# A change to a kernel

A Trainium2 kernel in raw Bass. Each change is traced through the code before it is run; then its result is given, and at the end why.

## The inputs

From the reference program:

~~~python
D_MODEL = 2048
BATCH = 1
SEQ = 256
DEPTH = 1
DEC_BATCH = 8
DEC_SEQ = 8
PAST_LEN = 2048
PAGE_SIZE = 128
N_META = 16
MIX_WIDTH = D_MODEL
GLA_WIDTH = MIX_WIDTH // 2
GLA_HEADS = 4
GLA_DV = GLA_WIDTH // GLA_HEADS
GLA_DK = GLA_DV // 2
GLA_KEY_WIDTH = GLA_HEADS * GLA_DK
GLA_RANK = 16
GLA_GATE_NORM = 16.0
GLA_CHUNK = 64
S5_WIDTH = MIX_WIDTH - GLA_WIDTH
S5_GROUP = 16
S5_GROUPS = S5_WIDTH // S5_GROUP
S5_STATE = 64
N_GROUPS = 4
EXPERTS_PER_GROUP = 8
N_EXPERTS = N_GROUPS * EXPERTS_PER_GROUP
EXPERT_HIDDEN = D_MODEL // 4
TOP_K = 2
EXPERT_BLOCK = 128
EPS = 1e-6
IN_COLS = 2 * GLA_KEY_WIDTH + 2 * GLA_WIDTH + GLA_RANK + S5_WIDTH
kernel_name = 'hymba_gla_s5_hmoe_step'
~~~

The reference program's inputs, by name, type and shape:

~~~text
x_prompt: float32 [1, 256, 2048]
x_sample: float32 [8, 8, 2048]
state_gla: float32 [1, 8, 4, 128, 256]
state_s5_re: float32 [1, 8, 64, 64]
state_s5_im: float32 [1, 8, 64, 64]
meta: float32 [16, 2048]
g_mix: float32 [1, 2048]
w_in: float32 [1, 2048, 4112]
w_gk2: float32 [1, 16, 512]
b_gk: float32 [1, 512]
g_gla: float32 [1, 4, 256]
lam_re: float32 [1, 64, 64]
lam_im: float32 [1, 64, 64]
log_dt: float32 [1, 64]
s5_b_re: float32 [1, 64, 64, 16]
s5_b_im: float32 [1, 64, 64, 16]
s5_c_re: float32 [1, 64, 16, 64]
s5_c_im: float32 [1, 64, 16, 64]
d_skip: float32 [1, 64, 16]
w_glu: float32 [1, 1024, 1024]
b_glu: float32 [1, 1024]
w_out: float32 [1, 2048, 2048]
g_ffn: float32 [1, 2048]
w_rg: float32 [1, 2048, 4]
b_rg: float32 [1, 4]
w_re: float32 [1, 4, 2048, 8]
b_re: float32 [1, 4, 8]
w_gate: float32 [1, 32, 2048, 512]
w_up: float32 [1, 32, 2048, 512]
w_down: float32 [1, 32, 512, 2048]
g_final: float32 [2048]
~~~

## The kernel

This version passes the check below. Parts that the changes do not touch are left out, as marked.

~~~python
import math
from contextlib import ExitStack
import concourse.bass as bass
from concourse import mybir
F32 = mybir.dt.float32
I32 = mybir.dt.int32
U32 = mybir.dt.uint32
BF16 = mybir.dt.bfloat16
ALU = mybir.AluOpType
ACT = mybir.ActivationFunctionType
AX = mybir.AxisListType
D = 2048
KT = D // 128
N_META, SEQ, NSEQ, DSEQ = 16, 256, 8, 8
NPRE = N_META + SEQ
NS = NSEQ * DSEQ
T = NPRE + NS
TO = SEQ + NS
XT_ROWS = T // 3
XW = 256
H, DK, DV = 4, 128, 256
# ... lines 22 to 24 left out
LC = 4
NCK, NPC, NCO, MC = T // LC, NPRE // LC, TO // LC, N_META // LC
# ... lines 27 to 32 left out
SPC = CL // DSEQ
NG, EPG, NE, HID = 4, 8, 32, 512
CAP = 32
EPR = 4
SLOTS = EPR * CAP
# ... lines 38 to 40 left out
GPAD = 8
NL = GPAD + NE
# ... lines 43 to 50 left out
NO_ROW = 4096
# ... lines 52 to 70 left out
        self.eng, self.sem, self.n = eng, sem, 0
# ... lines 72 to 74 left out
    def sync(self):
        if self.n:
            self.eng.wait_ge(self.sem, self.n)
class Region:
    def __init__(self, arena, start, size):
        self.arena, self.at, self.end = arena, start, start + size
    def take(self, *shape, parts=128):
        n = int(math.prod(shape))
        a = self.arena[0:parts, self.at:self.at + n]
        self.at += n
        assert self.at <= self.end, (self.at, self.end)
        if len(shape) == 1:
            return a
        names = "abcd"[:len(shape)]
        return a.rearrange(f"p ({' '.join(names)}) -> p {' '.join(names)}", **dict(zip(names[1:], shape[1:])))
# ... lines 90 to 94 left out
def build(nc, A):
    ctx = ExitStack()
    with ctx:
        def sem(name):
            return ctx.enter_context(nc.semaphore(name))
        arena = ctx.enter_context(nc.sbuf_tensor("arena", [128, ARENA], F32))
        ps = ctx.enter_context(nc.psum_tensor("ps", [128, 8, 512], F32))
        SIZE_A, SIZE_B, SIZE_C, SIZE_D = 24576, 8192, 5120, 12288
        at_b = SIZE_A
        at_c = at_b + SIZE_B
        at_d = at_c + SIZE_C
# ... lines 106 to 143 left out
        wpiece = [r.take(2048) for _ in range(12)]
        ring = [arena[:, at_b + 4096 * i:at_b + 4096 * (i + 1)] for i in range(2)]
        r = Region(arena, at_b, SIZE_B)
# ... lines 147 to 153 stand in the diff
        hsel, gfinX = r.take(512), r.take(512)
        xrow0 = Region(arena, at_c + D, D).take(D)
        yq = Region(arena, at_c + D, 512).take(512)
        xcol, wrow, wq, rowf, rowc = r.take(1), r.take(1), r.take(1), r.take(1), r.take(1)
        row_p, row_s = r.take(1).bitcast(I32), r.take(1).bitcast(I32)
# ... lines 159 to 165 left out
        xrow = r.take(D)
        diag = Region(arena, r.at - D, D).take(3, 4, 128)
        rt = Region(arena, at_b + SIZE_B - 1024, 1024)
        mixT = Region(arena, at_c, SIZE_C).take(16, TO)
        r = Region(arena, at_c, SIZE_C)
# ... lines 171 to 176 stand in the diff
        b_ld = r.take(2, NJ * GC)
        prm = r.take(21, NJ)
        r = Region(arena, at_c + 8 * TO, 8 * TO)
# ... lines 180 to 195 left out
        S = r.take(H, DV)
# ... lines 197 to 208 left out
        r = Region(arena, at_d, 2816)
        P1, P2, Gs = r.take(2, T), r.take(2, T), r.take(2, T)
        kts = r.take(512)
# ... lines 212 to 217 stand in the diff
        hmask = r.take(H)
        hsmask = r.take(H * SPC)
        gmix = r.take(KT)
# ... lines 221 to 226 left out
        at_x2 = r.at
# ... lines 228 to 234 left out
        gfin = Region(arena, at_x2, 2688).take(D)
        hlT = Region(arena, at_x2, 2688).take(6, 128)
        r = Region(arena, at_x2 + D, 640)
# ... lines 238 to 244 stand in the diff
        slotpi = r.take(1).bitcast(I32)
        ovexp = r.take(EPR * NOP).bitcast(I32)
        novf = r.take(1).bitcast(I32)
# ... lines 248 to 253 left out
        Lg = r.take(3, NL)
# ... lines 255 to 264 left out
        novb = r.take(NE)
# ... lines 266 to 272 stand in the diff
        x_loaded = [sem(f"x_loaded{t}") for t in range(3)]
# ... lines 274 to 277 left out
        s_stored, states_stored = sem("s_stored"), sem("states_stored")
# ... lines 279 to 331 left out
        stores = sem("stores")
        y_stored = sem("y_stored")
        hl_turned = sem("hl_turned")
        hl_copied = sem("hl_copied")
        res_loaded = sem("res_loaded")
        wout_done = sem("wout_done")
        h_added = sem("h_added")
        ffn_loaded = sem("ffn_loaded")
        wr_ready = sem("wr_ready")
        h_ss = sem("h_ss")
        h_rstd = sem("h_rstd")
        hn_ready = sem("hn_ready")
        hn_turned = sem("hn_turned")
        hnT_ready = sem("hnT_ready")
        logits_done = sem("logits_done")
# ... lines 347 to 353 left out
        piece_loaded = [sem(f"piece_loaded{i}") for i in range(12)]
        weights_used = sem("weights_used")
        p_step, p_half = sem("p_step"), sem("p_half")
        p_ready = sem("p_ready")
        x_turned = sem("x_turned")
        hn_stored = sem("hn_stored")
        xrow_cleared = sem("xrow_cleared")
        rows_named, row_known, rows_loaded = sem("rows_named"), sem("row_known"), sem("rows_loaded")
# ... lines 362 to 366 left out
        out_a, out_b = sem("out_a"), sem("out_b")
# ... lines 368 to 373 left out
        gains_loaded = sem("gains_loaded")
        spread_copied = sem("spread_copied")
        small_done = sem("small_done")
# ... lines 377 to 383 stand in the diff
        rowf_ready = sem("rowf_ready")
# ... lines 385 to 395 left out
        TR = [128, 128, 64]
# ... lines 397 to 408 left out
        hn_rows = nc.dram_tensor("hn_rows", (TO, D), F32, kind="Internal").ap()
# ... lines 410 to 415 left out
        def _(sp):
# ... lines 417 to 420 left out
            def load_chunk(n):
                kind, i = CHUNKS[n]
                if n >= 2:
                    k0, i0 = CHUNKS[n - 2]
                    if k0 == "out":
                        sp.wait_ge(wout_done, 3 * (i0 + 1))
# ... lines 427 to 458 left out
            for r_, name in enumerate(("state_s5_re", "state_s5_im")):
                src = A[name][0].rearrange("b (j g) p -> (b j) (g p)", g=2)
                for m in range(2):
                    sp.dma_start(st_ld[:, 2 * r_ + m, :], src[128 * m:128 * m + 128, :]).then_inc(c_loaded, 16)
            for r_, name in enumerate(("s5_c_re", "s5_c_im")):
                src = A[name][0].rearrange("(c g) x p -> (g x) c p", g=8)
                sp.dma_start(c_ld[:, r_], src).then_inc(c_loaded, 16)
            load_chunk(1)
            for r_, name in enumerate(("s5_b_re", "s5_b_im")):
                src = A[name][0].rearrange("(j g) p c -> (g p) j c", g=2)
                sp.dma_start(b_ld[:, r_, :].rearrange("p (j c) -> p j c", c=GC), src).then_inc(s5_loaded, 16)
            sp.wait_ge(masks_made, 1)
            for x in range(4):
                sp.dma_start(wgk[32 * x:32 * x + RANK], A["w_gk2"][0]).then_inc(small_loaded, 16)
            sp.dma_start(wa[:, :, 0:RANK], w_in[:, :, OFF_A:OFF_A + RANK]).then_inc(small_loaded, 16)
            for n in range(2, CIDX[("out", 2)]):
                load_chunk(n)
                if n == CIDX[("r", 3)]:
                    sp.wait_ge(h_used, NB)
# ... lines 478 to 480 left out
                if n == CIDX[("glu", 2)]:
                    sp.wait_ge(proj_done, TIDX[("glu", 0)])
# ... lines 483 to 485 left out
            def expert_weights(e, first, pieces, fine=False):
                step = 1 if fine else 2
                for j in pieces[::step]:
                    if j < 8:
                        name, at = ("w_gate", "w_up")[j // 2 % 2], 2 * (j // 4) + j % 2
                        src, used = A[name][0].rearrange("e (p k) n -> e p (k n)", k=KT), 4 * (j // 4) + 2 * (j % 2) + 2
                    else:
                        src, at, used = A["w_down"][0].rearrange("e (p k) n -> e p (k n)", k=4), j - 8, j + 1
                    if not fine:
                        used += 2 if j < 8 else 1
                    if first is not None:
                        sp.wait_ge(weights_used, 12 * first + (used - 12))
                    sp.dma_start(arena[:, 2048 * j:2048 * (j + step)],
                                 src[bass.ds(e, 1), :, 2048 * at:2048 * (at + step)].rearrange("e p n -> (e p) n"))\
                        .then_inc(piece_loaded[j], 16)
            sp.wait_ge(st_added, 2 * st_count(NCH))
            sp.dma_start(A["new_gla_prompt"][0, 0].rearrange("h k v -> k h v"), S).then_inc(s_stored, 16)
# ... lines 503 to 508 stand in the diff
                    sp.wait_ge(mix_gla, 2 * (NCH - 1))
# ... lines 510 to 517 stand in the diff
            n_over = sp.value_load(novf[0:1, 0:1], min_val=0, max_val=NOP)
            with sp.Fori(0, NOP) as o:
                with sp.If(n_over > o):
                    for i in range(EPR):
                        e = sp.value_load(ovexp[0:1, bass.ds(EPR * o + i, 1)], min_val=0, max_val=NE - 1)
# ... lines 523 to 528 left out
            for t in range(3):
                sp.wait_ge(fin_ready, t + 1)
                sp.dma_start(outs[t], hn[0:TR[t], t, :]).then_inc(y_stored, 16)
            sp.wait_ge(y_scattered, 32)
        @block.gpsimd
        def _(pool):
# ... lines 535 to 543 left out
            keep(ident, [[1, 128]], 0, -1).then_inc(ident_made, 1)
# ... lines 545 to 656 left out
            def cols(tab, a, b):
# ... lines 658 to 701 left out
            pool.dma_start(Wr[:, :, 0:NG], A["w_rg"][0].rearrange("(k p) g -> p k g", p=128)).then_inc(ffn_loaded, 16)
            for g_ in range(NG):
                pool.dma_start(Wr[:, :, GPAD + EPG * g_:GPAD + EPG * g_ + EPG],
                               A["w_re"][0, g_].rearrange("(k p) e -> p k e", p=128)).then_inc(ffn_loaded, 16)
            pool.wait_ge(ffn_loaded, (1 + NG) * 16)
            gp.memset(Wr[:, :, NG:GPAD], 0.0).then_inc(wr_ready, 1)
            pool.wait_ge(wr_ready, 1)
            gp.tensor_tensor(Wr, Wr, bc(gT2.unsqueeze(2), 2, NL), ALU.mult).then_inc(wr_ready, 1)
            pool.wait_ge(hl_copied, 2)
            for r_, name in enumerate(("re", "im")):
                pool.dma_start(A[f"new_s5_{name}_prompt"].rearrange("l b (j g) p -> (l b j) (g p)", g=2),
                               hlT[0:NJ, 3 * r_, :]).then_inc(stores, 16)
                dst = A[f"new_s5_{name}_sample"].rearrange("l b (j g) p -> (l b j) (g p)", g=2)
                for m in range(2):
                    pool.dma_start(dst[128 * m:128 * m + 128, :], hlT[:, 3 * r_ + 1 + m, :]).then_inc(stores, 16)
            pool.wait_ge(st_added, 2 * st_count(NCH))
            pool.wait_ge(mix_s5, 8)
            pool.wait_ge(s_stored, 16)
            pool.dma_start(hrow[:, 0, :], A["x_prompt"][0, 0:128, :]).then_inc(res_loaded, 16)
            pool.dma_start(hrow[:, 1, :], A["x_prompt"][0, 128:256, :]).then_inc(res_loaded, 16)
            pool.dma_start(hrow[0:NS, 2, :], A["x_sample"].rearrange("b t d -> (b t) d")).then_inc(res_loaded, 16)
            pool.wait_ge(stores, 6 * 16)
            pool.dma_start(gT, A["g_ffn"][0].rearrange("(p k) -> p k", k=KT)).then_inc(gains_loaded, 16)
            pool.dma_start(br[:, 0:NG], A["b_rg"].broadcast_to([128, NG])).then_inc(gains_loaded, 16)
# ... lines 726 to 733 stand in the diff
            st(gp.memset(Lg, 0.0))
            st(gp.memset(ssum, 1.0))
            st(gp.iota(sloti, pattern=[[1, SLOTS]], base=0, channel_multiplier=0))
            st(gp.iota(slotpi, pattern=[[0, 1]], base=0, channel_multiplier=1))
            st(gp.iota(toki, pattern=[[-128, 3]], base=NO_ROW, channel_multiplier=-1))
# ... lines 739 to 742 left out
            st.sync()
            st(gp.tensor_copy(iota32, iota32i))
# ... lines 745 to 751 stand in the diff
                st(gp.tensor_tensor(fold2[:, x], ident[:, 2 * CAP * x:2 * CAP * x + CAP],
                                    ident[:, 2 * CAP * x + CAP:2 * CAP * x + 2 * CAP], ALU.add))
            st(gp.tensor_copy(slotL.rearrange("p (x s) -> p x s", x=4), bc(sloti[:, SLOTS - CAP:SLOTS].unsqueeze(1), 1, 4)))
            st(gp.tensor_scalar(slotq, slotp, float(SLOTS * (NROUND - 1)), None, ALU.add))
            st(gp.tensor_tensor(x4h, hmask, iota32[:, 0:EPR], ALU.mult))
            st.sync()
            st(gp.tensor_scalar(slotL, slotL, float(SLOTS * (NROUND - 1)), None, ALU.add))
# ... lines 759 to 761 left out
            st.sync()
# ... lines 763 to 777 stand in the diff
                                    bounds_check=TO - 1, oob_is_err=False).then_inc(rows_loaded, 16)
            pool.wait_ge(spread_done, 2)
            gp.memset(xrow, 0.0).then_inc(xrow_cleared, 1)
            pool.wait_ge(xrow_cleared, 2)
            for m in range(1, NROUND):
                pool.wait_ge(row_known, m + 1)
                pool.wait_ge(rows_loaded, 16 * m)
                pool.wait_ge(x_turned, 4 * m)
                pool.indirect_dma_start(out=xrow, out_offset=None, in_=hn_rows,
                                        in_offset=bass.IndirectOffsetOnAxis(ap=rowid, axis=0),
                                        bounds_check=TO - 1, oob_is_err=False).then_inc(rows_loaded, 16)
# ... lines 789 to 791 left out
            pool.indirect_dma_start(out=A["y_prompt"].rearrange("b t (x d) -> (b t x) d", x=4),
                                    out_offset=bass.IndirectOffsetOnAxis(ap=row_p, axis=0), in_=yq, in_offset=None,
                                    bounds_check=4 * SEQ - 1, oob_is_err=False).then_inc(y_scattered, 16)
            pool.indirect_dma_start(out=A["y_sample"].rearrange("b t (x d) -> (b t x) d", x=4),
                                    out_offset=bass.IndirectOffsetOnAxis(ap=row_s, axis=0), in_=yq, in_offset=None,
                                    bounds_check=4 * NS - 1, oob_is_err=False).then_inc(y_scattered, 16)
        @block.scalar
        def _(act):
            sc = nc.scalar
            st = Steps(act, act_steps)
            act.dma_start(ldt_ld, A["log_dt"][0].rearrange("(j g) -> j g", g=2)).then_inc(ldt_loaded, 16)
            for r_, name in enumerate(("lam_re", "lam_im")):
                act.dma_start(lam_ld[:, r_, :], A[name][0].rearrange("(j g) p -> j (g p)", g=2)).then_inc(lam_loaded, 16)
            act.dma_start(gmix, A["g_mix"][0].rearrange("(p k) -> p k", k=KT)).then_inc(gmix_loaded, 16)
# ... lines 806 to 880 left out
            def evacuate(p):
# ... lines 882 to 894 left out
                elif kind in "qkv":
                    if kind == "v" and i == 0:
                        act.wait_ge(xn_turned, 12)
                    if kind == "q":
                        sc.activation(qT[:, 1:, i, :], src[:, 0:TO].rearrange("p (c i) -> p c i", i=CL), ACT.Copy,
                                      scale=DK ** -0.5).then_inc(proj_read, 1)
# ... lines 901 to 948 left out
            def scale_o(chunks):
                for c in chunks:
                    sc.activation(o_all[:, c, :], o_all[:, c, :], ACT.Copy, scale=gss[:, 16 + c:17 + c]).then_inc(o_scaled, 1)
# ... lines 952 to 988 left out
            for i in range(2):
                act.wait_ge(hl_turned, i + 1)
# ... lines 991 to 996 stand in the diff
                    if 3 * i + t:
                        act.wait_ge(h_ss, 3 * i + t)
                    sc.activation(hjunk[0:TR[t]], hrow[0:TR[t], t, 256 * i:256 * i + 256], ACT.Square,
                                  accum_out=ssp[0:TR[t], t, i:i + 1]).then_inc(h_ss, 1)
                for k in range(2):
                    act.wait_ge(hn_turned, 2 * i + k + 1)
                    sc.activation(hT[i % 2][:, k, :], ps[:, 2 + k, 0:TO], ACT.Copy).then_inc(hnT_ready, 1)
            act.wait_ge(logits_done, 1)
# ... lines 1005 to 1016 stand in the diff
                x_ = (x4.rearrange("p t g -> p (t g)"), x1.rearrange("p t g -> p (t g)"))[i]
                sc.activation(x_, x_, ACT.Exp).then_inc(ex_out, 1)
            def expert(m, i, inputs, last=False):
                n = EPR * m + i
                if isinstance(n, int) and n == 0:
                    act.wait_ge(small_done, 1)
                act.wait_ge(gu_turned, n + 1)
                sc.activation(Hs, gate_up(i)[:, :, 0, :], ACT.Silu).then_inc(silu_ready, 1)
                if last:
                    return
                act.wait_ge(weights_used, 12 * (n + 1))
                if not (isinstance(m, int) and m == 0):
                    act.wait_ge(sc_done, 6 * m)
                for x in range(2):
                    sc.activation(Os[CAP * i:CAP * i + CAP, 512 * x:512 * x + 512],
                                  ps[CAP * x:CAP * x + CAP, 6 + i % 2, :], ACT.Copy).then_inc(out_a, 1)
# ... lines 1033 to 1038 stand in the diff
                expert(m, 0, None)
                expert(m, 1, None)
# ... lines 1041 to 1051 left out
            def token_root(t):
# ... lines 1053 to 1056 left out
                sc.activation(ssum[0:TR[t], 8 + t:9 + t], ssum[0:TR[t], 8 + t:9 + t], ACT.Sqrt).then_inc(fin_rstd[t], 1)
# ... lines 1058 to 1066 left out
            sc.activation(hsel, ps[:, 6, :], ACT.Copy).then_inc(hsel_copied, 1)
# ... lines 1068 to 1075 left out
        def _(dve):
# ... lines 1077 to 1222 left out
            def forward(c):
# ... lines 1224 to 1233 left out
                for r_ in range(2):
                    first = P1[:, r_].rearrange("p (q m) -> p q m", q=4)[:, :, NPC:NCK:DSEQ // LC]
# ... lines 1236 to 1361 left out
            ve.reciprocal(gss[:, 16:16 + NCH - 1], g10).then_inc(o_rstd, 1)
# ... lines 1363 to 1374 left out
            for i in range(8):
                for t in range(3):
                    dve.wait_ge(wout_done, 3 * i + t + 1)
                    if t < 2:
                        d_ = hrow[:, t, 256 * i:256 * i + 256]
                        ve.tensor_tensor(d_, d_, ps[:, OB[i % 2][t], 0:256], ALU.add).then_inc(h_added, 1)
                    else:
# ... lines 1382 to 1384 left out
                        ve.tensor_tensor(d_, d_, ps[NS:2 * NS, OB[i % 2][t], 0:128], ALU.add).then_inc(h_added, 1)
            ve.memset(xrow0, 0.0).then_inc(xrow_cleared, 1)
            dve.wait_ge(wr_ready, 3)
            dve.wait_ge(h_ss, 24)
            for t in range(3):
                st(ve.tensor_reduce(hss[0:TR[t], t:t + 1], ssp[0:TR[t], t, :], AX.X, ALU.add))
            st.sync()
            ve.tensor_scalar(hss[:, 0:3], hss[:, 0:3], 1.0 / D, EPS, ALU.mult, ALU.add).then_inc(h_rstd, 1)
# ... lines 1393 to 1399 stand in the diff
            dve.wait_ge(gains_loaded, 3 * 16)
            dve.wait_ge(wr_ready, 3)
            dve.wait_ge(h_rstd, 3)
# ... lines 1403 to 1409 stand in the diff
                st(ve.max(gmx[:, t, :], Lg[:, t, 0:GPAD]))
            st.sync()
            for t in range(3):
                st(ve.max_index(gix[:, t, :], gmx[:, t, :], Lg[:, t, 0:GPAD]))
            ve.tensor_tensor(x4, Lg[:, :, 0:NG], bc(gmx[:, :, 0:1], 2, NG), ALU.subtract).then_inc(ex_in, 1)
# ... lines 1415 to 1465 left out
            st(ve.reciprocal(ewt[:, :, 0:1], u1[2]))
# ... lines 1467 to 1473 stand in the diff
            st(ve.tensor_tensor(ov, ovc, ov, ALU.subtract))
# ... lines 1475 to 1510 left out
            def spread_copies():
                for i, dst in enumerate((slotB, ewtB)):
                    dve.wait_ge(spread_done, i + 1)
                    ve.tensor_copy(dst, ps[:, 4 + 2 * i:6 + 2 * i, 0:TO]).then_inc(spread_copied, 1)
            def way_back(m, column=slotp):
# ... lines 1516 to 1520 left out
                else:
                    dve.wait_ge(whalf, m)
                    ve.tensor_scalar(slotp, slotp, float(SLOTS), None, ALU.add).then_inc(wstep, 1)
# ... lines 1524 to 1530 left out
            def add_part(m, i, last=False):
                t, j = i // 2, i % 2
                b_ = 2 if last and j else 4
                dve.wait_ge(sc_done, 6 * m + i + 1)
                d_ = hrow[0:TR[t], t, 1024 * j:1024 * j + 1024]
                ve.tensor_tensor(d_, d_, ps[0:TR[t], b_:b_ + 2, :].rearrange("p b c -> p (b c)"), ALU.add)\
# ... lines 1537 to 1543 stand in the diff
                        select(sel)
                if back:
                    for x in range(5):
                        add_part(m - 1, x)
                dve.wait_ge(weights_used, 12 * n + 8)
# ... lines 1549 to 1555 stand in the diff
                dve.wait_ge(silu_ready, n + 1)
                ve.tensor_tensor(HT, Hs, gate_up(i)[:, :, 1, :], ALU.mult)\
# ... lines 1558 to 1568 stand in the diff
                    dve.wait_ge(sc_done, 6 * m)
# ... lines 1570 to 1584 stand in the diff
                      .then_inc((xT_a, xT_b)[i % 2], 1)
            def select(m):
                dve.wait_ge(p_ready, 3 * m)
                ve.tensor_scalar(slot, slot, float(SLOTS), None, ALU.add).then_inc(p_step, 1)
                dve.wait_ge(p_step, m)
                for t in range(3):
                    ve.tensor_scalar(Psel[:, t], slot, destf[:, t, 0:1], None, ALU.is_equal).then_inc(p_half, 1)
                dve.wait_ge(p_half, 3 * m + 3)
                for t in range(3):
# ... lines 1594 to 1603 stand in the diff
                expert(m, 2, None)
                expert(m, 3, m + 1, None, m + 2)
            expert(NROUND - 2, 0, None, NROUND - 1)
# ... lines 1607 to 1614 stand in the diff
                    expert(o + (NROUND - 1), 0, o + (NROUND - 1), None, o + (NROUND + 1))
                    for i in range(1, EPR):
                        expert(o + (NROUND - 1), i, None)
                dve.nop()
            dve.wait_ge(gains_loaded, 4 * 16)
            def last_norm(t):
                rr = slice(0, TR[t])
                x_ = ssum[rr, 8 + t:9 + t]
                dve.wait_ge(fin_rstd[t], 1)
                ve.tensor_scalar(x_, x_, 1.0 / D, EPS, ALU.mult, ALU.add).then_inc(fin_ss[t], 1)
                dve.wait_ge(fin_rstd[t], 2)
                ve.reciprocal(ssum[rr, 12 + t:13 + t], x_).then_inc(fin_ss[t], 1)
                dve.wait_ge(fin_ss[t], 2)
                ve.scalar_tensor_tensor(out=hn[rr, t, :], in0=hrow[rr, t, :], scalar=ssum[rr, 12 + t:13 + t],
                                        in1=gfin[rr], op0=ALU.mult, op1=ALU.mult).then_inc(fin_ready, 1)
# ... lines 1630 to 1636 left out
            for t in range(3):
                ve.tensor_scalar(Psel[:, t], slotL, destf[:, t, 0:1], None, ALU.is_equal).then_inc(p_half, 1)
# ... lines 1639 to 1654 left out
            ve.tensor_scalar(rowf, ps[:, 1, 0:1], -4.0, 4.0 * NO_ROW, ALU.mult, ALU.add).then_inc(rowf_ready, 1)
# ... lines 1656 to 1685 left out
        def _(pe):
# ... lines 1687 to 1786 left out
            def gla_back(c):
# ... lines 1788 to 1798 left out
                if c:
                    te.matmul(ps[:, 6, 0:DV], PTm[c % 2], Vn[c % 2], start=True, stop=False, skip_group_check=True)
                    for s_ in range(SPC if sample else 1):
                        for h_ in range(H):
# ... lines 1803 to 1805 left out
                            last = s_ == (SPC if sample else 1) - 1
# ... lines 1807 to 1923 left out
            for i in range(8):
# ... lines 1925 to 1927 left out
                for t in range(3):
                    if t == 2 and i:
                        pe.wait_ge(h_added, 3 * i)
                    elif i >= 2:
                        pe.wait_ge(h_added, 3 * (i - 2) + t + 1)
# ... lines 1933 to 1946 left out
            logits(7).then_inc(logits_done, 1)
# ... lines 1948 to 1957 left out
            def gather(m, quarters=range(4), sel=0):
                pe.wait_ge(p_ready, 3 * (sel + 1))
                pe.wait_ge(hn_ready, 3)
                for i in quarters:
# ... lines 1962 to 1965 left out
                    for k in range(4):
                        for t in range(3):
                            mm = te.matmul(ps[:, 2 + i % 2, SLOTS * k:SLOTS * (k + 1)], hn[0:TR[t], t, 4 * i + k:D:KT],
                                           Psel[0:TR[t], t, :], start=(t == 0), stop=(t == 2))
                    mm.then_inc(x_turned, 1)
# ... lines 1971 to 2000 stand in the diff
                    if k % 2:
                        mm.then_inc(spread_done, 1)
            def add_back(m, i, last=False):
# ... lines 2004 to 2006 left out
                if i == 0:
# ... lines 2008 to 2010 left out
                    pe.wait_ge(out_a, 2 * EPR * m + 2 * done)
                    pe.wait_ge(out_b, 2 * EPR * m + 2 * done)
# ... lines 2013 to 2017 left out
                for x in range(2):
                    mm = te.matmul(ps[0:TR[t], b_ + x, :], Wsel[rows, 128 * t:128 * t + TR[t]],
                                   Os[rows, 1024 * j + 512 * x:1024 * j + 512 * x + 512], start=True, stop=True)
                mm.then_inc(sc_done, 1)
# ... lines 2022 to 2028 stand in the diff
                  .then_inc(rows_named, 1)
                pe.wait_ge(last_added, 6)
                for t in range(3):
                    for x in range(4):
                        mm = te.matmul(ps[CAP * x:CAP * x + CAP, 6, :], Psel[0:TR[t], t, CAP * x:CAP * x + CAP],
                                       hrow[0:TR[t], t, 512 * x:512 * x + 512], start=(t == 0), stop=(t == 2))
                mm.then_inc(hsel_done, 1)
            def expert(m, i, inputs, ahead=None, rows_of=None):
# ... lines 2037 to 2042 stand in the diff
                    turn_rows(0, None, range(2))
                else:
                    if rows_of is not None and i == 0:
# ... lines 2046 to 2053 left out
                for q in range(4):
# ... lines 2055 to 2058 left out
                    if q % 2 == 0:
                        pe.wait_ge(piece_loaded[2 * q], 16 * (n + 1))
                        pe.wait_ge(piece_loaded[2 * q + 2], 16 * (n + 1))
                    elif last or (first and i == 1):
                        pe.wait_ge(piece_loaded[2 * q - 1], 32 if last else 16)
                        pe.wait_ge(piece_loaded[2 * q + 1], 32 if last else 16)
# ... lines 2065 to 2077 left out
                        turn_rows(0, None, range(2 + q, 3 + q))
                if back:
# ... lines 2080 to 2086 stand in the diff
                    pe.wait_ge(rconst, 2)
                for k in range(4):
                    at = 256 * (i % 2) + 2 * CAP * k
                    mm = te.matmul(ps[:, 1, at:at + 2 * CAP], GUs[:, k:HID:4], fold2.rearrange("p x t -> p (x t)"),
                                   start=True, stop=True)
                mm.then_inc(gu_turned, 1)
# ... lines 2093 to 2118 stand in the diff
                expert(m, 0, None, m + 1)
# ... lines 2120 to 2159 left out
~~~

## The check

Each version is built for the chip and then run in the instruction-level simulator with its race detector on. The run must end, and the outputs must be finite and agree with the reference within bounds. A version can fail by a data race, a semaphore race, a deadlock, NaN or inf, wrong values, a read of memory that it has not written, or a refusal by the build. The simulator fills memory that was never written with NaN and refuses most reads of bytes that still belong to an earlier tile.

## Change 1, to the kernel above

~~~diff
--- before.py
+++ after.py
@@ -147,7 +147,7 @@
         Psel = r.take(3, SLOTS)
         slot = r.take(SLOTS)
         destf = r.take(3, 2)
-        tokf, toki = r.take(3), r.take(3).bitcast(I32)
+        toki = r.take(3).bitcast(I32)
         rowid = r.take(1).bitcast(I32)
         fold, slotL = r.take(128), r.take(128)
         Psel2 = Region(arena, r.at, 384).take(3, SLOTS)
@@ -171,6 +171,7 @@
         Os = r.take(D)
         slotB, ewtB = r.take(2, TO), r.take(2, TO)
         Wh, Wsel = r.take(2, TO), r.take(TO)
+        row_scale, tok = r.take(128), r.take(3, 2)
         r = Region(arena, at_c, 8 * TO)
         lam_ld = r.take(2, 128, parts=NJ)
         st_ld = r.take(4, 128)
@@ -212,6 +213,7 @@
         ets = r.take(4, 17, 4)
         hrow = Region(arena, at_d, 6144).take(3, D)
         hn = Region(arena, at_d + 6144, 6144).take(3, D)
+        next_down = [arena[:, at_d + 6144 + 2048 * k:at_d + 8192 + 2048 * k] for k in range(3)]
         r = Region(arena, at_x, ARENA - at_x)
         ident = r.take(128)
         cmaskP = r.take(128)
@@ -238,7 +240,7 @@
         Wr = r.take(KT, NL)
         r = Region(arena, at_x + 128, 128)
         br, ssp, hss = r.take(NL), r.take(3, 8), r.take(8)
-        hT = [Region(arena, at_d + 6144 + 2 * D + 2 * TO * b, 2 * TO).take(2, TO) for b in range(2)]
+        hT = [Region(arena, at_x2 + 2 * TO * b, 2 * TO).take(2, TO) for b in range(2)]
         r = rt
         ewt = r.take(3, 2)
         slotp = r.take(1)
@@ -266,7 +268,7 @@
         logT = Region(arena, at_b + D, 2 * TO).take(2, TO, parts=NL)
         ovcmp = r.take(EPR * NOP, NE)
         ovf = r.take(EPR * NOP)
-        hjunk = Region(arena, at_d + 6144 + 1024, 256).take(256)
+        hjunk = Region(arena, at_x2 + 4 * TO, 256).take(256)
         xss = Region(arena, at_g + 1024, 16).take(3)
         rstd_x = Region(arena, at_u + 4 * 4 * NCK, 384).take(3, 128)
         rstd_row = Region(arena, at_u + 4 * 4 * NCK + 384, T).take(T)
@@ -377,7 +379,7 @@
         fin_ss = [sem(f"fin_ss{t}") for t in range(3)]
         fin_rstd = [sem(f"fin_rstd{t}") for t in range(3)]
         fin_ready = sem("fin_ready")
-        wskip = sem("wskip")
+        rows_scaled = sem("rows_scaled")
         gfinX_loaded = sem("gfinX_loaded")
         wrow_ready = sem("wrow_ready")
         wq_ready = sem("wq_ready")
@@ -503,6 +505,12 @@
             for i in range(2):
                 sp.dma_start(A["new_gla_sample"][0, SPC * i:SPC * i + SPC].rearrange("s h k v -> k s h v"), sstate[i])\
                     .then_inc(states_stored, 16)
+            def store_rows(c):
+                cols = slice(256 * c, 256 * c + 256)
+                sp.wait_ge(h_added, 3 * c + 2)
+                sp.dma_start(hn_rows[0:SEQ, cols].rearrange("(t p) d -> p t d", p=128), hrow[:, 0:2, cols]).then_inc(hn_stored, 16)
+                sp.wait_ge(h_added, 3 * c + 3)
+                sp.dma_start(hn_rows[SEQ:TO, cols], hrow[0:NS, 2, cols]).then_inc(hn_stored, 16)
             for i in range(2, 8):
                 load_chunk(CIDX[("out", i)])
                 if i == 2:
@@ -510,8 +518,20 @@
                     sp.wait_ge(states_stored, 32)
                 if i < 5:
                     expert_weights(0, None, range(4 * i - 8, 4 * i - 4))
+                if i == 6:
+                    sp.wait_ge(s_stored, 16)
+                    sp.wait_ge(hl_copied, 2)
+                    sp.wait_ge(wr_ready, 2)
+                    sp.wait_ge(piece_loaded[8], 16)
+                    sp.wait_ge(piece_loaded[10], 16)
+                    down = A["w_down"][0, 1].rearrange("(p k) n -> p (k n)", k=4)
+                    sp.dma_start(arena[:, at_d + 6144:at_d + 6144 + 4096], down[:, 0:4096]).then_inc(piece_loaded[8], 16)
+                    sp.dma_start(next_down[2], down[:, 4096:6144]).then_inc(piece_loaded[10], 16)
+                store_rows(i - 2)
+            store_rows(6)
+            store_rows(7)
             expert_weights(1, 1, [0, 2, 1, 3, 4, 6, 5, 7], True)
-            expert_weights(1, 1, range(8, 12))
+            expert_weights(1, 1, [11], True)
             with sp.Fori(2, NE - EPR) as e:
                 expert_weights(e, e, range(12))
             sp.wait_ge(small_done, 1)
@@ -726,8 +746,6 @@
             pool.dma_start(br[:, GPAD:], A["b_re"].rearrange("l g e -> l (g e)").broadcast_to([128, NE])).then_inc(gains_loaded, 16)
             st(gp.memset(hss, 1.0))
             gp.memset(br[:, NG:GPAD], -BIG).then_inc(wr_ready, 1)
-            pool.wait_ge(gains_loaded, 3 * 16)
-            pool.dma_start(gfin, A["g_final"].rearrange("(a d) -> a d", a=1).broadcast_to([128, D])).then_inc(gains_loaded, 16)
             pool.wait_ge(wout_done, 24)
             st(gp.memset(ones, 1.0))
             st(gp.memset(tri, 1.0))
@@ -745,7 +763,7 @@
             st(gp.tensor_copy(egrp.rearrange("p (g e) -> p g e", g=NG), bc(iota32i[:, 0:NG].unsqueeze(2), 2, EPG)))
             st(gp.tensor_copy(slot, sloti))
             st(gp.tensor_copy(slotp, slotpi))
-            st(gp.tensor_copy(tokf, toki))
+            st(gp.tensor_copy(tok[:, :, 0], toki))
             st.sync()
             pool.sem_inc(rconst, 1)
             for x in range(2):
@@ -763,15 +781,15 @@
             st(gp.tensor_tensor(xcol, x4h[:, 0:1], x4h[:, 1:2], ALU.add))
             st.sync()
             pool.sem_inc(rconst, 1)
-            for t in range(3):
-                pool.wait_ge(hn_ready, t + 1)
-                pool.dma_start(hn_rows[128 * t:128 * t + TR[t], :], hn[0:TR[t], t, :]).then_inc(hn_stored, 16)
+            pool.wait_ge(logits_done, 1)
+            pool.wait_ge(h_ss, 24)
+            pool.wait_ge(gains_loaded, 3 * 16)
+            pool.dma_start(gfin, A["g_final"].rearrange("(a d) -> a d", a=1).broadcast_to([128, D])).then_inc(gains_loaded, 16)
             for x in range(4):
                 pool.dma_start(gfinX[CAP * x:CAP * x + CAP], A["g_final"][512 * x:512 * x + 512]
                                .rearrange("(a d) -> a d", a=1).broadcast_to([CAP, 512])).then_inc(gfinX_loaded, 16)
-            pool.wait_ge(logits_done, 1)
             pool.wait_ge(xrow_cleared, 1)
-            pool.wait_ge(hn_stored, 48)
+            pool.wait_ge(hn_stored, 16 * 16)
             pool.wait_ge(row_known, 1)
             pool.indirect_dma_start(out=xrow0, out_offset=None, in_=hn_rows,
                                     in_offset=bass.IndirectOffsetOnAxis(ap=rowid, axis=0),
@@ -991,6 +1009,7 @@
                 sc.activation(hlT[:, 3 * i:3 * i + 3, :], ps[:, 2 + i, 0:384].rearrange("p (a b) -> p a b", b=128),
                               ACT.Copy).then_inc(hl_copied, 1)
             load_table(ACT.Sqrt)
+            act.wait_ge(stores, 6 * 16)
             for i in range(8):
                 for t in range(3):
                     act.wait_ge(h_added, 3 * i + t + 1)
@@ -1005,12 +1024,9 @@
             sc.activation(logT[:, 1], ps[64:64 + NL, 7, 0:TO], ACT.Copy).then_inc(logitsT_ready, 1)
             act.wait_ge(h_rstd, 1)
             sc.activation(hss[:, 0:3], hss[:, 0:3], ACT.Sqrt).then_inc(h_rstd, 1)
-            act.wait_ge(h_rstd, 3)
             def scale_h(t):
-                sc.activation(hn[0:TR[t], t, :], hrow[0:TR[t], t, :], ACT.Copy, scale=hss[0:TR[t], 4 + t:5 + t])\
+                sc.activation(hn[0:TR[t], t, :], hrow[0:TR[t], t, :], ACT.Copy, scale=tok[0:TR[t], t, 1:2])\
                   .then_inc(hn_ready, 1)
-            for t in range(3):
-                scale_h(t)
             load_table(ACT.Exp)
             for i in range(2):
                 act.wait_ge(ex_in, i + 1)
@@ -1033,6 +1049,9 @@
             load_table(ACT.Silu)
             expert(0, 0, 0)
             expert(0, 1, None)
+            act.wait_ge(h_rstd, 3)
+            for t in range(3):
+                scale_h(t)
             expert(0, 2, None)
             expert(0, 3, 1)
             with act.Fori(1, NROUND - 2) as m:
@@ -1393,7 +1412,7 @@
             dve.wait_ge(logitsT_ready, 1)
             ve.tensor_tensor(logT[:, 0], logT[:, 1], ps[0:NL, 7, 0:TO], ALU.add).then_inc(logitsT_ready, 1)
             dve.wait_ge(h_rstd, 2)
-            ve.reciprocal(hss[:, 4:7], hss[:, 0:3]).then_inc(h_rstd, 1)
+            ve.reciprocal(tok[:, :, 1], hss[:, 0:3]).then_inc(h_rstd, 1)
             dve.wait_ge(rconst, 1)
             st(ve.tensor_copy(tri16, tri))
             st(ve.tensor_copy(ones16, ones))
@@ -1403,7 +1422,7 @@
             dve.wait_ge(logits_turned, 1)
             for t in range(3):
                 rr = slice(0, TR[t])
-                st(ve.scalar_tensor_tensor(out=Lg[rr, t, :], in0=ps[rr, 4, NL * t:NL * t + NL], scalar=hss[rr, 4 + t:5 + t],
+                st(ve.scalar_tensor_tensor(out=Lg[rr, t, :], in0=ps[rr, 4, NL * t:NL * t + NL], scalar=tok[rr, t, 1:2],
                                            in1=br[rr], op0=ALU.mult, op1=ALU.add))
             st.sync()
             for t in range(3):
@@ -1467,7 +1486,7 @@
             st.sync()
             st(ve.tensor_tensor(ewt[:, :, 1:2], ewt[:, :, 0:1], x1, ALU.mult))
             dve.wait_ge(rows_named, 1)
-            ve.tensor_scalar(rowid, ps[:, 3, 0:1], -1.0, float(NO_ROW), ALU.mult, ALU.add).then_inc(row_known, 1)
+            ve.tensor_scalar(rowid, ps[:, 1, 0:1], -1.0, float(NO_ROW), ALU.mult, ALU.add).then_inc(row_known, 1)
             st.sync()
             st(ve.tensor_tensor_scan(ovc, ones[:, 0:NE], ov, 0.0, ALU.mult, ALU.add))
             st.sync()
@@ -1537,7 +1556,7 @@
                     .then_inc(last_added if last else sc_added, 1)
             def expert(m, i, inputs, ahead=None, sel=None, column=slotp):
                 n, first = EPR * m + i, isinstance(m, int) and m == 0
-                back, start = i == 0 and not first, first and not i
+                back, start, late = i == 0 and not first, first and not i, first and i == 1
                 if i == 0 and inputs is not None:
                     x_parts(inputs)
                     if sel is not None and not start:
@@ -1549,7 +1568,7 @@
                 ve.tensor_copy(GUs, ps[:, 0, :]).then_inc(gu_copied, 1)
                 if start:
                     select(sel)
-                elif ahead is not None:
+                elif ahead is not None and not late:
                     name_row(ahead)
                 if i and inputs is not None:
                     x_parts(inputs)
@@ -1558,11 +1577,11 @@
                     .then_inc(hid_ready, 1)
                 if back:
                     add_part(m - 1, 5)
-                if start:
+                if late:
                     to_diagonals()
-                elif i == 0:
+                elif back:
                     way_back(m, column)
-                elif sel is not None:
+                elif sel is not None and not start:
                     select(sel)
                 dve.wait_ge(weights_used, 12 * (n + 1))
                 if not first:
@@ -1570,15 +1589,26 @@
                 for x in range(2, 4):
                     ve.tensor_copy(Os[CAP * i:CAP * i + CAP, 512 * x:512 * x + 512],
                                    ps[CAP * x:CAP * x + CAP, 6 + i % 2, :]).then_inc(out_b, 1)
-                if start:
+                if late:
                     spread_copies()
                     name_row(ahead)
                     way_back(m, column)
             def name_row(m):
                 dve.wait_ge(rows_named, m + 1)
+                ve.tensor_scalar(row_scale, ident, ps[:, 3, 1:2], None, ALU.mult)
                 ve.tensor_scalar(rowid, ps[:, 3, 0:1], -1.0, float(NO_ROW), ALU.mult, ALU.add).then_inc(row_known, 1)
+            def scale_rows(i):
+                x = xrow0.rearrange("p (c k) -> p c k", k=KT)[:, :, 4 * i:4 * i + 4]
+                ve.tensor_scalar(x, x, ps[:, 1, 1:2], None, ALU.mult).then_inc(rows_scaled, 1)
             def x_parts(m):
+                first = isinstance(m, int) and m == 0
+                if first:
+                    dve.wait_ge(rows_loaded, 16)
+                    scale_rows(0)
+                    scale_rows(1)
                 for i in range(4):
+                    if first and 1 <= i < 3:
+                        scale_rows(i + 1)
                     dve.wait_ge(x_turned, 4 * m + i + 1)
                     ve.tensor_tensor(xT[:, 4 * i:4 * i + 4], ps[:, 2 + i % 2, :].rearrange("p (k t) -> p k t", k=4),
                                      bc(gT[:, 4 * i:4 * i + 4].unsqueeze(2), 2, SLOTS), ALU.mult)\
@@ -1594,10 +1624,11 @@
                     ve.scalar_tensor_tensor(out=Psel[:, t], in0=slot, scalar=destf[:, t, 1:2], in1=Psel[:, t],
                                             op0=ALU.is_equal, op1=ALU.add).then_inc(p_ready, 1)
             dve.wait_ge(dest_ready, 1)
-            expert(0, 0, 0, 1, 1)
-            expert(0, 1, None)
+            expert(0, 0, 0, None, 1)
+            expert(0, 1, None, 1)
             expert(0, 2, None)
             expert(0, 3, 1, None, 2)
+            dve.wait_ge(hn_ready, 3)
             with dve.Fori(1, NROUND - 2) as m:
                 expert(m, 0, None, m + 1)
                 expert(m, 1, None)
@@ -1607,8 +1638,8 @@
             for i in range(1, EPR):
                 expert(NROUND - 2, i, None, None, NROUND if i == EPR - 1 else None)
             dve.wait_ge(whalf, NROUND - 1)
-            ve.tensor_scalar(slotp, slotp, float(SLOTS), None, ALU.add).then_inc(wskip, 1)
-            dve.wait_ge(wskip, 1)
+            st(ve.tensor_scalar(slotp, slotp, float(SLOTS), None, ALU.add))
+            st.sync()
             n_over = dve.value_load(novf[0:1, 0:1], min_val=0, max_val=NOP)
             with dve.Fori(0, NOP) as o:
                 with dve.If(n_over > o):
@@ -1971,30 +2002,37 @@
             def name_first_rows():
                 for t in range(3):
                     pe.wait_ge(p_ready, t + 1)
-                    mm = te.matmul(ps[:, 3, 0:1], Psel[0:TR[t], t, :], tokf[0:TR[t], t:t + 1], start=(t == 0), stop=(t == 2))
+                    mm = te.matmul(ps[:, 1, 0:2], Psel[0:TR[t], t, :], tok[0:TR[t], t, :], start=(t == 0), stop=(t == 2))
                 mm.then_inc(rows_named, 1)
             def name_rows(m):
                 pe.wait_ge(p_ready, 3 * (m + 1))
                 for t in range(3):
-                    mm = te.matmul(ps[:, 3, 0:1], Psel[0:TR[t], t, :], tokf[0:TR[t], t:t + 1], start=(t == 0), stop=(t == 2))
+                    mm = te.matmul(ps[:, 3, 0:2], Psel[0:TR[t], t, :], tok[0:TR[t], t, :], start=(t == 0), stop=(t == 2))
                 mm.then_inc(rows_named, 1)
             def turn_rows(m, loads=None, quarters=range(4)):
                 first = isinstance(m, int) and m == 0
-                pe.wait_ge(rows_loaded, 16 * (m + 1) if loads is None else 16 * (loads + 1))
+                if not first:
+                    pe.wait_ge(rows_loaded, 16 * (m + 1) if loads is None else 16 * (loads + 1))
                 for i in quarters:
+                    if first:
+                        pe.wait_ge(rows_scaled, i + 1)
                     if i == 2:
                         pe.wait_ge(xT_a, 2 * m + 1)
                     if i == 3:
                         pe.wait_ge(xT_b, 2 * m + 1)
                     for k in range(4):
-                        mm = te.transpose(ps[:, 2 + i % 2, SLOTS * k:SLOTS * (k + 1)], (xrow0 if first else xrow)[:, 4 * i + k:D:KT], ident)
+                        out = ps[:, 2 + i % 2, SLOTS * k:SLOTS * (k + 1)]
+                        if first:
+                            mm = te.transpose(out, xrow0[:, 4 * i + k:D:KT], ident)
+                        else:
+                            mm = te.matmul(out, xrow[:, 4 * i + k:D:KT], row_scale, start=True, stop=True)
                     mm.then_inc(x_turned, 1)
             def spread():
                 pe.wait_ge(diag_ready, 12)
                 for k in range(4):
-                    if k == 2:
-                        pe.wait_ge(out_a, 2)
-                        pe.wait_ge(out_b, 2)
+                    if k >= 2:
+                        pe.wait_ge(out_a, 2 * k - 2)
+                        pe.wait_ge(out_b, 2 * k - 2)
                     for t in range(3):
                         mm = te.matmul(ps[:, 4 + k, 128 * t:128 * t + TR[t]], ones[0:TR[t], :],
                                        diag[0:TR[t], t, k, 0:TR[t]], start=True, stop=True)
@@ -2022,7 +2060,7 @@
             def take_rows(m):
                 pe.wait_ge(p_ready, 3 * (m + 3))
                 for t in range(3):
-                    te.matmul(ps[:, 1, 0:1], Psel[0:TR[t], t, :], tokf[0:TR[t], t:t + 1], start=(t == 0), stop=(t == 2))
+                    te.matmul(ps[:, 1, 0:1], Psel[0:TR[t], t, :], tok[0:TR[t], t, 0:1], start=(t == 0), stop=(t == 2))
                 pe.wait_ge(wrow_ready, 1)
                 pe.wait_ge(rconst, 2)
                 te.matmul(ps[:, 1, 1:2], fold[SLOTS - CAP:SLOTS, :], wrow[SLOTS - CAP:SLOTS], start=True, stop=True)\
@@ -2037,6 +2075,7 @@
                 n, first = EPR * m + i, isinstance(m, int) and m == 0
                 back = i == 0 and not first
                 start = first and not i
+                late = first and i == 1
                 last = rows_of is not None and i == EPR - 1
                 if start:
                     name_first_rows()
@@ -2080,7 +2119,7 @@
                     add_back(m - 1, 4)
                 elif i and inputs is not None:
                     turn_rows(inputs)
-                if ahead is not None and not start:
+                if ahead is not None and not late:
                     name_rows(ahead)
                 pe.wait_ge(gu_copied, n + 1)
                 if start:
@@ -2093,26 +2132,26 @@
                 if back:
                     add_back(m - 1, 5)
                 pe.wait_ge(hid_ready, n + 1)
-                if first and i == 1:
+                if first and i == 2:
                     pe.wait_ge(spread_copied, 2)
-                elif not first or i >= 2:
+                if not first or i >= 2:
                     pe.wait_ge(out_a, 2 * (n - 1))
                     pe.wait_ge(out_b, 2 * (n - 1))
                 for k in range(4):
                     if k % 2 == 0:
                         pe.wait_ge(piece_loaded[8 + k], 16 * (n + 1))
-                    elif last:
-                        pe.wait_ge(piece_loaded[8 + k], 16)
+                    elif last or (late and k == 3):
+                        pe.wait_ge(piece_loaded[8 + k], 32 if last and k == 3 else 16)
                     for x in range(4):
                         mm = te.matmul(ps[CAP * x:CAP * x + CAP, 6 + i % 2, :], HT[:, k, :],
-                                       wpiece[8 + k][:, 512 * x:512 * x + 512],
+                                       (next_down[k] if late and k < 3 else wpiece[8 + k])[:, 512 * x:512 * x + 512],
                                        start=(k == 0), stop=(k == 3))
                     mm.then_inc(weights_used, 1)
-                if start:
+                if late:
                     spread()
                     name_rows(ahead)
-            expert(0, 0, 0, 1)
-            expert(0, 1, None)
+            expert(0, 0, 0)
+            expert(0, 1, None, 1)
             expert(0, 2, None)
             expert(0, 3, 1)
             with pe.Fori(1, NROUND - 2) as m:
~~~

### Trace

1. Hunks in order.
- `tokf` removed; later names in region B move down 3 words.
- Region C gains `row_scale` (128) and `tok` (3×2).
- `next_down[0..2]` alias `hn[:, 0..2]`.
- `hT` and `hjunk` move to `at_x2`, over `gfin` and `hlT`.
- `wskip` becomes `rows_scaled`.
- SP: `store_rows` copies `hrow` to `hn_rows`; expert 1's down weights load early into `next_down`; only piece 11 loads late.
- Pool: the `gfin` load moves later; writes `tok[:, :, 0]`; waits `hn_stored` 256.
- ACT: waits `stores` 96; `scale_h` moves after `expert(0, 1)`.
- DVE: reciprocal into `tok[:, :, 1]`; first `rowid` from bank 1; `row_scale`; `scale_rows`; `spread_copies` moves to expert 1.
- PE: two-column naming; later turns multiply by `row_scale`; `spread` moves to expert 1 with new waits.

2. Space of C. `Os` 2048, `slotB` and `ewtB` 640 each, `Wh` 640, `Wsel` 320 make 4288; adding 128 + 6 gives 4422 of 5120 words, provided `Os` is the first take. `tok` sits at 4416–4421, clear of `xrow0` (2048–4095). `hT` takes `at_x2` 0–1279 and `hjunk` 1280–1535, below `Wr` at 2048.

3. Is `tok` written while `mixT`, which fills all of C, is still read? Pool writes after `pool.wait_ge(wout_done, 24)`. The DVE reciprocal follows `dve.wait_ge(h_rstd, 2)`, downstream of all 24 `h_added`. PE reads `tok` after `p_ready`, which DVE raises later than `dve.wait_ge(rconst, 1)` and `dve.wait_ge(h_rstd, 3)`. Both columns are written on all 128 partitions, since `hss` was set to 1.0.

4. `hT` over `hlT` (0–767). The six state stores read `hlT`; `act.wait_ge(stores, 6 * 16)` precedes the first new write. `gfin` then overwrites `hT` and `hjunk`: Pool waits `logits_done` 1 (PE has finished reading `hT`) and `h_ss` 24 (last `hjunk` write). Pool's earlier `wait_ge(stores, 96)` covers `hlT`. The 64 on `gains_loaded` still arrives.

5. `store_rows`: c = 0..5 inside the loop, then 6 and 7, two DMAs each: 16 × 16 = 256, matching the Pool wait. At i = 7, `store_rows(5)` needs `h_added` 18, from chunk 5, already loaded. No cycle. `hrow` is next written in `add_part` of round 1, which lies behind `rows_loaded` 16 and so behind `hn_stored` 256.

6. `piece_loaded` counts. Expert 0 gives slots 8 and 10 a 16 each; SP waits for both before the early DMAs bring 32, which expert 1 awaits at k = 0 (`next_down[0]`, `[1]`) and k = 2 (`next_down[2]`). Piece 11 with `fine`: `used` = 12, wait `weights_used` 12·1 + 0 = 12, slot 11 gets 16; PE waits 16 at `late and k == 3` and 32 for the last expert. Slot 9 stays at 16 for `last`. Expert 2's load into pieces 8–9 waits 24 + 10 − 12 = 22, past expert 0's reads. What occupied region D at 6144 earlier is covered by three waits whose users are left out.

7. `scale_h` overwrites `next_down`. ACT's `expert(0, 1)` waits `weights_used` 24, which the k = 3 matmuls raise; the Trainium skill, "TensorE: Matmul & The Clock Gate", states that matmuls complete in program order, so all `next_down` reads are done.

8. Bank 1 for first naming. PE writes `ps[:, 1, 0:2]`; DVE reads it for `rowid` after `rows_named` 1 and in four `scale_rows`. The next PE write is the `fold2` turn after `gu_copied` 1, raised by DVE later than those reads. `scale_rows(i)` covers columns ≡ 4i..4i+3 mod 16, the ones `xrow0[:, 4*i+k:D:KT]` reads. Bank 3 is written at quarter 1 without the old `rows_loaded` wait, but `rows_scaled` 2 implies it. `scale_rows(2)` comes before the wait on `x_turned` 2, which needs only `rows_scaled` 2; `scale_rows(3)` precedes the wait for 3. No cycle.

9. `spread` at expert 1. DVE `to_diagonals` follows `hid_ready` 2; PE waits `diag_ready` 12 after its down matmuls. k = 2 (bank 6) waits `out_a`, `out_b` 2; k = 3 (bank 7) waits 4, raised by ACT and DVE after `weights_used` 24 and before `spread_copies`. Expert 2's write to bank 6 waits `spread_copied` 2; expert 3's to bank 7 follows. Experts 0 and 1 write banks 6 and 7 with no wait in the printed lines, but behind DVE's `hid_ready`. `diag` aliases `xrow`; Pool clears it after `spread_done` 2, then gathers. The chain runs.

10. `row_scale` write in `name_row` has no `then_inc`. Reader: PE `turn_rows(m)` after `rows_loaded` 16(m+1), whose gather follows `row_known` m+1, raised by the next DVE instruction. The Trainium skill, "PSUM — Partial Sum Buffer", gives the VectorE queue as strict FIFO and engine-attached increments as firing on completion. The increment sits on the successor, not on the writer; whether that counts as completion of the writer is the open point. Overwrite: `name_row(m+1)` waits `rows_named` m+2, raised by PE after `turn_rows(m)` in order, and DVE has passed `x_turned` 4m+4. PE's rewrite of bank 3 after the `row_scale` read rests on the same successor increment.

11. Values. Rows hold raw h; `x.T @ diag(rstd)` scales each slot column by its token's reciprocal root, equal to the old normalised transpose. Empty slots give scale 0 on finite zeroed or stale rows. In the passing code `ahead` names rows at i = 0 of round m for m+1; round 0 now does so at i = 1, giving `rows_named` 2 for `name_row(1)`. Is `Psel` still selection 1 then? `select(1)` runs in expert (0,0), `select(2)` in (0,3), after DVE waited `rows_named` 2. `p_ready` 6 is the PE wait. Counts agree.

12. `way_back(0)` moves one expert later and writes `Wh`, `Wsel` after `spread_copies`; `add_back(0)` comes in round 1. Bank 3 in round 0: `name_rows(1)` writes it after DVE's `x_parts(0)` reads, ordered through `gu_copied` 2.

13. Removed waits. `hn_ready` on Pool goes with the stores of `hn`. `gather` keeps `pe.wait_ge(hn_ready, 3)`; DVE adds the same wait before round 1's `add_part` writes `hrow`, which `scale_h` reads. ACT's `h_rstd` 3 moves with `scale_h`. The `wskip` replacement uses `st` and `st.sync()`; the body of `st` is left out. DVE's last normalisation writes `hn` after the final roots.

14. Operand legality. `ps[:, 3, 1:2]` and `ps[:, 1, 1:2]` are pointer scalars in PSUM, which the PSUM page excludes from the one-tensor limit. The fp32 two-column matmul writes one bank; `tok[rr, t, 1:2]` is an SBUF scalar starting at partition 0.

15. Weighing. No certain deadlock, count mismatch or unwritten read appeared. The possible faults are races: first the `row_scale` write without its own increment, then the early load into region D, then lines left out. The riskiest new access is PE's read of `row_scale`, closed by `.then_inc(row_known, 1)` on the following VectorE instruction through `pool.wait_ge(row_known, m + 1)`. The forecast is a pass, with a data race the main alternative.

Verdict before the run: it passes the check (chance of passing: 62 in 100).

### Result

The version passed the check. It also gave the right result on a Trainium2 chip.

## Why change 1 passed

A near version failed with a data race:

~~~text
RaceCondition: Single-core race (core 0)
READ(arena) without proper synchronization with prior op WRITE(arena) which is DVE instruction #680, but this READ is only synchronized with DVE instructions through #675.
Prior Instruction I-3155 : DVE TensorScalarPtr wait:S[p_ready]>=3 out=[dt.float32@arena_set+24960:[[53188, 128], [1, 128]]] in=[dt.float32@arena_set+24960:[[53188, 128], [1, 128]], 128] op0=AluOpType.add reverse0=False op1=AluOpType.bypass reverse1=False apply_transpose=False is_tensor_scalar_addr=False is_scalar_tensor_tensor=False is_tensor_tensor_scan=False negate_second_output=False  update:S[p_step]++1
[cut]
~~~

From that version to this one:

~~~diff
--- before.py
+++ after.py
@@ -1582,5 +1582,5 @@
                 elif back:
                     way_back(m, column)
-                elif sel is not None:
+                elif sel is not None and not start:
                     select(sel)
                 dve.wait_ge(weights_used, 12 * (n + 1))
@@ -1618,6 +1618,4 @@
                 ve.tensor_scalar(slot, slot, float(SLOTS), None, ALU.add).then_inc(p_step, 1)
                 dve.wait_ge(p_step, m)
-                if isinstance(m, int) and m == 1:
-                    dve.nop()
                 for t in range(3):
                     ve.tensor_scalar(Psel[:, t], slot, destf[:, t, 0:1], None, ALU.is_equal).then_inc(p_half, 1)
~~~

The riskiest place is DVE's `expert(0, 0, 0, None, 1)`. With `start` true and `sel` = 1, `select(sel)` runs once after the `GUs` copy. The change turns the later chain into `if late` / `elif back` / `elif sel is not None`. For m = 0, i = 0 neither `late` nor `back` holds, so only `and not start` stops a second `select(1)`.

The near version lacked that guard. The second `select(1)` adds to `slot` again after `p_ready` >= 3 and raises `p_step` from 1 to 2. `dve.wait_ge(p_step, m)` asks for 1, already met by the first call, so nothing waits on the new write. The message fits: the prior write is 128 wide, in place, `op0=AluOpType.add`, waits `S[p_ready]>=3` and updates `S[p_step]`. Its address 24960 is `at_b` + 384, which is `slot`. The numbers fit the second call: the `p_half` wait of the first call covers the third `is_equal` (#675), and three `scalar_tensor_tensor` instructions and the `HT` product lie between it and the new add (#680). The reader is cut off in the message; the next read of `slot` in the code is the `is_equal`. The diff also drops a `dve.nop()` after the `p_step` wait; it neither raises nor awaits a semaphore, so it did not order that read.

The rule comes from the code: one `select(m)` per m keeps `p_step` equal to m. The Trainium skill, "VectorE: DVE Perf Modes", states that a VectorE read of the previous VectorE instruction's output can be stale on trn2 without a semaphore. The second call would also move `slot` one round too far. The old code was protected because `if start` led that chain.

The trace in hindsight. The trace never tested the guard `and not start`. Step 11 came nearest, placing `select(1)` in expert (0,0) and `select(2)` in (0,3), but it did not ask whether `select(1)` could run twice. Step 1 also left that hunk out.

The doubt in step 10, the `row_scale` write without its own increment, is settled for the checker: no race was raised. One correct chip run shows no harm but does not prove the order. Steps 6 and 13 rested on left-out lines (earlier users of region D, the body of `st`). The proviso of step 2 holds in the printed code: `Os = r.take(D)` directly follows `r = Region(arena, at_c, SIZE_C)`. The pass clears steps 6 and 13 for this run.

To carry over. When a change reorders an `if`/`elif` chain whose first branch shielded a call, run each (m, i) case through it and count the calls of every helper that waits on its own semaphore count. One extra call leaves a wait such as `wait_ge(p_step, m)` already met, and the read that follows is unordered.
